# A change to a kernel

A Trainium2 kernel in Tile for eight cores. Each change is traced through the code before it is run; then its result is given, and at the end why.

## The inputs

From the reference program:

~~~python
D_MODEL = 1024
BATCH = 1
SEQ = 1024
DEPTH = 2
N_A = DEPTH // 2
N_B = DEPTH - N_A
HEAD_DIM = 64
MIX_WIDTH = D_MODEL
MEM_LEN = 256
MEM_HEADS = 4
MEM_WIDTH = MEM_HEADS * HEAD_DIM
MAIN_WIDTH = MIX_WIDTH - MEM_WIDTH
POOL_WINDOWS = (2, 4, 8, 16)
POOL_GROUPS = len(POOL_WINDOWS)
POOL_GROUP_DIM = MAIN_WIDTH // POOL_GROUPS
SWA_Q_HEADS = MAIN_WIDTH // HEAD_DIM
SWA_KV_HEADS = 4
SWA_GROUP = SWA_Q_HEADS // SWA_KV_HEADS
KV_WIDTH = 2 * SWA_KV_HEADS * HEAD_DIM
MEM_KV_WIDTH = 2 * MEM_WIDTH
WINDOW = 128
BLOCK = 128
D_FF = 4 * D_MODEL
EPS = 1e-6
kernel_name = "yoco_pool_swa_sink_hybrid"
_drawn_inputs = setup_float32
def setup_float32(seed: int = 0) -> dict:
    key = jax.random.key(0)
    ks = jax.random.split(key, 20)
    f32 = jnp.float32
    def nrm(k, shape, scale):
        return jax.random.normal(k, shape, f32) * scale
    def gain(k, shape):
        return 1.0 + 0.02 * jax.random.normal(k, shape, f32)
    return {
        "x": nrm(ks[0], (BATCH, SEQ, D_MODEL), 1.0),
        "mem": nrm(ks[1], (BATCH, MEM_LEN, D_MODEL), 1.0),
        "norm_mix": gain(ks[2], (DEPTH, D_MODEL)),
        "w_in": nrm(ks[3], (DEPTH, D_MODEL, MIX_WIDTH), D_MODEL ** -0.5),
        "pool_w": nrm(ks[4], (N_A, POOL_GROUPS, POOL_GROUP_DIM, POOL_GROUP_DIM), POOL_GROUP_DIM ** -0.5),
        "pool_scale": gain(ks[5], (N_A, MAIN_WIDTH)),
        "kv_norm": gain(ks[6], (D_MODEL,)),
        "w_kv": nrm(ks[7], (D_MODEL, KV_WIDTH), D_MODEL ** -0.5),
        "k_norm": gain(ks[8], (HEAD_DIM,)),
        "q_norm": gain(ks[9], (N_B, HEAD_DIM)),
        "sinks": nrm(ks[10], (N_B, SWA_Q_HEADS), 0.5),
        "mem_norm": gain(ks[11], (DEPTH, D_MODEL)),
        "w_mem_kv": nrm(ks[12], (DEPTH, D_MODEL, MEM_KV_WIDTH), D_MODEL ** -0.5),
        "mem_q_norm": gain(ks[13], (DEPTH, HEAD_DIM)),
        "mem_k_norm": gain(ks[14], (DEPTH, HEAD_DIM)),
        "w_out": nrm(ks[15], (DEPTH, MIX_WIDTH, D_MODEL), MIX_WIDTH ** -0.5),
        "norm_mlp": gain(ks[16], (DEPTH, D_MODEL)),
        "w_up": nrm(ks[17], (DEPTH, D_MODEL, D_FF), D_MODEL ** -0.5),
        "w_down": nrm(ks[18], (DEPTH, D_FF, D_MODEL), D_FF ** -0.5),
    }
def setup_float32(seed=0):
    import zlib
    import numpy as np
    out = dict(_drawn_inputs(seed))
    spreads = {}
    factors = {'norm_mix': 3.985,
     'pool_scale': 4.198,
     'kv_norm': 8.0,
     'k_norm': 8.0,
     'q_norm': 8.0,
     'sinks': 200.0,
     'mem_norm': 8.0,
     'mem_q_norm': 8.0,
     'mem_k_norm': 8.0,
     'norm_mlp': 2.696}
    for name, (base, spread) in spreads.items():
        noise = np.random.default_rng([zlib.crc32(name.encode()), seed]).standard_normal(out[name].shape)
        drawn = base * np.exp(spread * noise) if base else spread * noise
        out[name] = __import__('jax').numpy.asarray(drawn.astype(out[name].dtype))
    for name, factor in factors.items():
        out[name] = (out[name] * factor).astype(out[name].dtype)
    return out
def setup_inputs():
    return {k: jnp.asarray(v).astype(jnp.bfloat16) for k, v in setup_float32(0).items()}
~~~

## The kernel

This version passes the check below. Parts that the changes do not touch are left out, as marked.

~~~python
from contextlib import ExitStack
from concourse import bass, mybir
from concourse.libnrt import PhysicalAddress
from concourse.replica_groups import get_dma_mask_from_physical, logical_to_physical_core_id
F32 = mybir.dt.float32
F16 = mybir.dt.float16
BF = mybir.dt.bfloat16
ACT = mybir.ActivationFunctionType
OP = mybir.AluOpType
AX = mybir.AxisListType
EPS = 1e-6
NEG = -1.0e30
def input_shard_spec():
    return {
        "w_up": (None, None, "hbm"),
        "w_down": (None, "hbm", None),
        "pool_w": (None, "hbm", None, None),
        "pool_scale": (None, "hbm"),
        "sinks": (None, "hbm"),
    }
def kernel(tc, ins, outs):
    with ExitStack() as es:
        _body(tc, ins, outs, es)
def _body(tc, ins, outs, es):
# ... lines 25 to 32 left out
    def mm_ps(name):
        tag = {"q_ps": "kq", "mk_ps": "kq", "kv_ps": "kq", "s_ps": "mm", "o_ps": "mm", "st_ps": "mm", "ms_ps": "mm",
               "v_ps": "mm", "mv_ps": "mm"}.get(name, "z")
        return ps.tile([128, 512], F32, name=name, tag=tag, bufs=2)
    def tr_ps(name):
        return ps.tile([128, 8, 128], F16, name=name, tag="tr", bufs=2)
# ... lines 39 to 41 left out
    recvs = {(k, b, n): per.tile([128, 512], F16, name=f"rc_{k}{b}{n}") for k in "od" for b in (1, 0) for n in (0, 1)}
    kvo = [per.tile([128, 512], F16, name=f"kvo{b}") for b in range(2)]
    kvr = [per.tile([128, 512], F16, name=f"kvr{b}") for b in range(2)]
    gat = [per.tile([128, 3, 1024], BF, name=f"gat{b}") for b in range(2)]
    NX = 22
    slot = [0]
    wi = [wts.tile([128, 8, 384], BF, name="wi0", tag="wi"), None]
    wq = [wts.tile([128, 8, 128], BF, name="wq0", tag="wq"), None]
    wmk = [wts.tile([128, 8, 2, 128], BF, name="wmk0", tag="wmk0"), wts.tile([128, 8, 2, 128], BF, name="wmk1")]
    wo = [wts.tile([128, 4, 1024], BF, name="wo0", tag="wo"), None]
    wb = wts.tile([128, 4, 384], BF, name="wb")
    grow = cst.tile([32, 128], BF, name="grow")
    grow2 = cst.tile([70, 128], BF, name="grow2")
    G_MIX, G_MEM = (0, 8), (16, 24)
    G_MLP, G_KV, G_PS, G_MQ, G_MK, G_Q, G_K = (32, 40), 48, 56, 96, 98, 100, 101
    act.dma_start(out=grow[0:16, :], in_=ins["norm_mix"][:, :].rearrange("l (c p) -> (l c) p", p=128))
    act.dma_start(out=grow[16:32, :], in_=ins["mem_norm"][:, :].rearrange("l (c p) -> (l c) p", p=128))
    xs = [per.tile([128, 1024], BF, name=f"x{b}", tag=f"xk{b}") for b in range(2)]
    xh = per.tile([32, 1024], BF, name="xh", tag="fin0")
    mem_sb = [per.tile([128, 1024], BF, name=f"mem{c}", tag=f"sb{c}") for c in range(2)]
# ... lines 62 to 68 left out
    ids = cst.tile([128, 8], F32, name="ids")
    gp.iota(ids[:], [[1, 8]], base=0, channel_multiplier=0, allow_small_or_imprecise_dtypes=True)
    par = cst.tile([128, 4, 2], F32, name="par")
    gp.iota(par[:], [[0, 4], [1, 2]], base=0, channel_multiplier=0, allow_small_or_imprecise_dtypes=True)
    idc = cst.tile([128, 2], F32, name="idc")
    eps = cst.tile([128, 1], F32, name="eps")
    gp.memset(eps[:], EPS)
    ident = cst.tile([128, 128], F16, name="ident")
# ... lines 77 to 79 left out
    identb = cst.tile([128, 128], BF, name="identb")
# ... lines 81 to 83 left out
    iot = cst.tile([128, 128], F32, name="iot")
    gp.iota(iot[:], [[1, 128]], base=0, channel_multiplier=-1, allow_small_or_imprecise_dtypes=True)
    tok1 = cst.tile([128, 16], F32, name="tok1")
# ... lines 87 to 95 left out
    sink_raw = cst.tile([128, 6], BF, name="sink_raw")
# ... lines 97 to 102 left out
    def after(d, ins, why):
        tc.add_manual_dep(d.ins, ins.ins.name,
                          mybir.DependencyInfo(mybir.DependencyClass.Sync, mybir.DependencyReason.DATA), reason=why)
    def load(out_, in_):
        depth = ahead[0]
        d = sp.dma_start(out=out_, in_=in_)
        inflight.append(d)
        if gate:
            after(d, gate.pop(), "an exchange goes first")
        if len(inflight) > depth:
            after(d, inflight[-1 - depth], "bounded queue ahead of the exchanges")
    def load_wi(l):
        v = ins["w_in"][l].rearrange("(c p) n -> p c n", p=128)
        if l == 0:
            load(wq[0][:], v[:, :, bass.ds(t_ * 128 + 768, 128)])
            load(wi[l][:], v[:, :, bass.ds(t_ * 384, 384)])
        else:
            wi[1] = wts.tile([128, 8, 384], BF, name="wi1", tag="wi")
            wq[1] = wts.tile([128, 8, 128], BF, name="wq1", tag="wq")
            for i in range(3):
                for a in range(2):
                    load(wi[1][:, :, 128 * i + 64 * a:128 * i + 64 * a + 64], v[:, :, bass.ds(t_ * 384 + 192 * a + 64 * i, 64)])
            load(wq[1][:], v[:, :, bass.ds(t_ * 128 + 768, 128)])
    def load_pair_cols(dst, src):
        v = src.rearrange("(c p) n -> p c n", p=128)
        for a in range(2):
            load(dst[:, :, a, :], v[:, :, bass.ds(t_ * 128 + 256 * a, 128)])
    def load_wo(l):
        v = ins["w_out"][l]
        if l == 1:
            wo[1] = wts.tile([128, 4, 1024], BF, name="wo1", tag="wo")
        if l == 0:
            load(wo[l][:, 0:3, :], v[bass.ds(t_ * 384, 384), :].rearrange("(c p) n -> p c n", p=128))
        else:
            for a in range(2):
                load(wo[l][64 * a:64 * a + 64, 0:3, :], v[bass.ds(t_ * 384 + 192 * a, 192), :].rearrange("(c p) n -> p c n", p=64))
        load(wo[l][:, 3, :], v[bass.ds(t_ * 128 + 768, 128), :])
    wu = [[None] * 8, [None] * 8]
    wd = [[None] * 8, [None] * 8]
    def load_up(l, rng=range(8)):
        v = ins["w_up"][l].rearrange("(c p) n -> p c n", p=128)
        for i in rng:
            wu[l][i] = wts.tile([128, 8, 256], BF, name=f"wu{l}_{i}", tag=f"wu{i}")
            load(wu[l][i][:], v[:, :, 256 * i:256 * i + 256])
    def load_down(l):
        v = ins["w_down"][l].rearrange("(i c p) (a n) -> a i p c n", p=128, c=4, a=2)
        for i in range(8):
            wd[l][i] = wts.tile([128, 4, 512], BF, name=f"wd{l}_{i}", tag=f"wd{i}")
            load(wd[l][i][:], v[i // 4, i % 4])
# ... lines 152 to 162 left out
    def xchg(dst, src, step, exp_ns=1500):
        i = slot[0]
        slot[0] += 1
        for arm in tc.SwitchCoreId([mybir.EngineType.Pool], n=128):
            L = arm.logical
# ... lines 168 to 176 left out
    def kv_send(b):
        i = slot[0]
        slot[0] += 1
        for arm in tc.SwitchCoreId([mybir.EngineType.Pool], n=128):
            L = arm.logical
# ... lines 182 to 193 left out
    def gather(b, n, src):
        i = slot[0]
        slot[0] += 1
        for arm in tc.SwitchCoreId([mybir.EngineType.Pool], n=128):
            L = arm.logical
            base, r = L - L % 8, L % 8
            tgt = logical_to_physical_core_id(base)
            pa = PhysicalAddress.from_phys(tgt)
            if r >= 2 and r % 2 == n:
                hs = slice(512 * n, 512 * n + 512)
                coll[0].remote_dma(gat[b][:, r // 2 - 1, hs], src[:, hs], remote_sem=coll[0].sems[i], pid=pa.pnc,
                                   routing_id=pa.rid, dma_engine_mask=get_dma_mask_from_physical(arm.pa.phys, tgt))
            if r == 0:
                tot = sum(get_dma_mask_from_physical(logical_to_physical_core_id(base + q), tgt).bit_count()
                          for q in range(2 + n, 8, 2))
                coll[0].wait_inc(coll[0].sems[i], tot, acquire=[gat[b][:, :, 512 * n:512 * n + 512]], expected_ns=2000)
    gc1 = cst.tile([128, 32], F32, name="gc1")
    gc2 = cst.tile([128, 70], F32, name="gc2")
    kg = cst.tile([128, 3], F32, name="kg")
    def gain_tables():
        dve.tensor_copy(out=grow2[64:70, 64:128], in_=grow2[64:70, 0:64])
        gt2_ps = ps.tile([128, 128], BF, name="gt2_ps", tag="tr", bufs=2)
        pe.transpose(gt2_ps[:, 0:70], grow2[:], identb[0:70, 0:70])
        dve.tensor_copy(out=gc2[:], in_=gt2_ps[:, 0:70])
        dve.scalar_tensor_tensor(out=kg[:, 0:2], in0=gcol(G_MQ, 2), scalar=0.125, in1=gcol(G_MK, 2),
                                 op0=OP.mult, op1=OP.mult)
        dve.scalar_tensor_tensor(out=kg[:, 2:3], in0=gcol(G_Q, 1), scalar=0.125, in1=gcol(G_K, 1),
                                 op0=OP.mult, op1=OP.mult)
    def gcol(base, cnt):
        return gc1[:, base:base + cnt] if base < 32 else gc2[:, base - 32:base - 32 + cnt]
    def gb(base, n=128, cnt=8):
        return gcol(base, cnt).unsqueeze(2).to_broadcast([128, cnt, n])
    def small(name, n=1):
        return wk.tile([128, n], F32, name=name, tag=name, bufs=4)
    uid = [0]
    def keep(n=1):
        uid[0] += 1
        return cst.tile([128, n], F32, name=f"k{uid[0]}")
    class Stats:
        def __init__(self, n=128):
            self.n, self.ss, self.t = n, keep(2), {}
        def half(self, src, i):
            n = self.n
            junk = wk.tile([128, 512], BF, name="junk", tag="junk", bufs=1)
            act.activation(out=junk[0:n, :], in_=src[:, 512 * i:512 * i + 512], func=ACT.Square, scale=1.0 / 32,
                           accum_out=self.ss[0:n, i:i + 1])
        def full(self, src):
            n = self.n
            junk = wk.tile([128, 1024], BF, name="junkf", tag="part", bufs=2)
            act.activation(out=junk[0:n, :], in_=src[:], func=ACT.Square, scale=1.0 / 32, accum_out=self.ss[0:n, 0:1])
        def close(self, whole=False):
            n = self.n
            ms, ln = self.t["ms"], self.t["ln"] = keep(), keep()
            if whole:
                self.t["ms"] = ms = self.ss[:, 0:1]
            else:
                dve.tensor_tensor(out=ms[0:n, :], in0=self.ss[0:n, 0:1], in1=self.ss[0:n, 1:2], op=OP.add)
            act.activation(out=ln[0:n, :], in_=ms[0:n, :], func=ACT.Ln, bias=eps[0:n, :])
        def need(self, *keys):
            n, ln = self.n, self.t["ln"]
            for key in keys:
# ... lines 255 to 261 left out
                elif key == "dg":
                    et = small("et")
                    dve.tensor_scalar(out=et[:], in0=self.t["ms"][:], scalar1=EPS, scalar2=EPS, op0=OP.add, op1=OP.mult)
                    t = self.t[key] = wk.tile([128, 128], BF, name="dg", tag="dg", bufs=6)
                    dve.tensor_scalar(out=t[:], in0=ident[:], scalar1=et[:], scalar2=None, op0=OP.mult)
        def __getitem__(self, key):
            return self.t[key][0:self.n, :]
    class Transposer:
        def __init__(self, src, n, idn):
            self.src, self.n, self.idn, self.tp = src, n, idn, [None, None]
        def pe(self, hf):
            n = self.n
            tp = self.tp[hf] = ps.tile([128, 4, 128], self.src.dtype, name="tp", tag="tr", bufs=2)
            for c in range(4):
                k = 4 * hf + c
                pe.transpose(tp[:, c, 0:n], self.src[0:n, 128 * k:128 * k + 128], self.idn[0:n, 0:n])
        def evac(self, hf, dst, g0):
            dve.tensor_tensor(out=dst[:, 4 * hf:4 * hf + 4, :], in0=self.tp[hf][:, :, 0:self.n],
                              in1=gb(g0 + 4 * hf, self.n, 4), op=OP.mult)
    def proj_T(dst_ps, wfn, xT, tsl):
        for c in range(8):
            pe.matmul(dst_ps, wfn(c), xT[:, c, tsl], start=(c == 0), stop=(c == 7))
    class KeyNorm:
        def __init__(self, kps, sts, col, dst):
            self.kps, self.sts, self.col, self.dst, self.n = kps, sts, col, dst, 128 * len(sts)
        def square(self):
            self.sq = wk.tile([128, 256], BF, name="ksq", tag="ksq")
            act.activation(out=self.sq[:, 0:self.n], in_=self.kps, func=ACT.Square)
        def mean(self):
            self.mp = mm_ps("ms_ps")
            for i, st in enumerate(self.sts):
                sl = slice(128 * i, 128 * i + 128)
                pe.matmul(self.mp[:, sl], bdo[:], self.sq[:, sl], start=True, stop=False)
                pe.matmul(self.mp[:, sl], onesb[:], st.t["dg"][:], start=False, stop=True)
        def rsqrt(self):
            n = self.n
            self.rk = wk.tile([128, 256], F32, name="rk", tag="rk")
            act.activation(out=self.rk[:, 0:n], in_=self.mp[:, 0:n], func=ACT.Ln)
            act.activation(out=self.rk[:, 0:n], in_=self.rk[:, 0:n], func=ACT.Exp, scale=-0.5)
        def apply(self):
            for a in range(2):
                pr = slice(64 * a, 64 * a + 64)
                dve.scalar_tensor_tensor(out=self.dst[pr, a, :], in0=self.kps[pr], scalar=kg[pr, self.col:self.col + 1],
                                         in1=self.rk[pr, 0:self.n], op0=OP.mult, op1=OP.mult)
    def halves(ap):
        return ap.rearrange("p (x y) -> p x y", y=64)[:, ::3, :]
    class Queries:
        def __init__(self, nt, st):
            self.nt, self.st, self.qps = nt, st, mm_ps("q_ps" if nt > 1 else "q0_ps")
        def proj(self, i, wfn, xT):
            proj_T(self.qps[:, 128 * i:128 * i + 128], wfn, xT, slice(0, 128))
        def square(self):
            n = 128 * self.nt
            self.sq = wk.tile([128, 512], BF, name="qsq", tag="qsq")
            act.activation(out=self.sq[:, 0:n], in_=self.qps[:, 0:n], func=ACT.Square)
        def mean(self):
            n = 128 * self.nt
            self.sp = mm_ps("st_ps")
            pe.matmul(self.sp[:, 0:n], bdo[:], self.sq[:, 0:n], start=True, stop=False)
            pe.matmul(self.sp[:, 0:n], onesb[:], self.st.t["dg"][:].unsqueeze(1).to_broadcast([128, self.nt, 128]),
                      start=False, stop=True)
        def rsqrt(self):
            n = 128 * self.nt
            self.rq = wk.tile([128, 512], F32, name="rq", tag="zr")
            act.activation(out=self.rq[:, 0:n], in_=self.sp[:, 0:n], func=ACT.Ln)
            act.activation(out=self.rq[:, 0:n], in_=self.rq[:, 0:n], func=ACT.Exp, scale=-0.5)
        def apply(self):
            n = 128 * self.nt
            self.qT = wk.tile([128, 512], F16, name="qT", tag="qT", bufs=3)
            dve.tensor_tensor(out=self.qT[:, 0:n], in0=self.qps[:, 0:n], in1=self.rq[:, 0:n], op=OP.mult)
    class Unit:
        def finish_p(self, other=None):
            dve.reciprocal(out=self.sm[:], in_=self.sm[:])
            for a, eng in ((1, other or dve), (0, dve)):
                eng.tensor_scalar(out=self.e[:, a, 0:256], in0=self.e[:, a, 0:256], scalar1=self.sm[:, a:a + 1],
                                  scalar2=None, op0=OP.mult)
        def turn(self):
            self.tp = ps.tile([128, 4, 128], F16, name="ptp", tag="tr", bufs=2)
            for a in range(2):
                for c in range(2):
                    pe.transpose(self.tp[:, 2 * a + c, :], self.e[:, a, 128 * c:128 * c + 128], ident[:])
        def turn_evac(self):
            self.pT = wk.tile([128, 4, 128], F16, name="pT", tag="pT", bufs=3)
            act.copy(out=self.pT[:], in_=self.tp[:])
        def pv(self):
            self.o = mm_ps("o_ps")
            for k in range(4):
                a, c = k // 2, k % 2
                pe.matmul(self.o[:, 0:128], self.values(c, a), self.pT[:, k, :], start=(k == 0), stop=(k == 3))
        def out(self):
            dve.tensor_copy(out=self.dst, in_=self.o[:, 0:128])
    class MemUnit(Unit):
        def __init__(self, l, q, tile_, dst):
            self.l, self.q, self.t, self.dst = l, q, tile_, dst
        def values(self, c, a):
            return mvp[self.l][:, c, 128 * a:128 * a + 128]
        def scores(self):
            self.s = mm_ps("s_ps")
            pe.matmul(self.s[:], self.q.qT[:, 128 * self.t:128 * self.t + 128],
                      mkp[self.l][:].rearrange("p a m -> p (a m)"), start=True, stop=True)
        def logits(self):
            self.s3 = self.s[:].rearrange("p (a m) -> p a m", a=2)
            self.nb = small("mnb", 2)
            dve.tensor_reduce(out=self.nb[:], in_=self.s3, axis=AX.X, op=OP.max, negate=True)
        def exps(self):
            self.e = wk.tile([128, 2, 260], F16, name="se", tag="se", bufs=3)
            self.sm = small("ssm", 2)
            for a in range(2):
                act.activation(out=self.e[:, a, 0:256], in_=self.s3[:, a, :], func=ACT.Exp, bias=self.nb[:, a:a + 1],
                               accum_out=self.sm[:, a:a + 1])
    sbt = [per.tile([128, 2, 260], F32, name=f"sbt{i}", tag=f"sb{i}") for i in range(3)]
    class SwaUnit(Unit):
        def __init__(self, b, i, q, dst):
            self.b, self.i, self.q, self.dst = b, i, q, dst
        def values(self, c, a):
            return (kvr, kvo)[c][self.b][:, 256 + 128 * a:384 + 128 * a]
        def scores(self):
            self.s = mm_ps("s_ps")
            b, qT = self.b, self.q.qT[:, 128 * self.i:128 * self.i + 128]
            pe.matmul(self.s[:, 256:512], qT, kvo[b][:, 0:256], start=True, stop=True)
            pe.matmul(self.s[:, 0:256], qT, kvr[b][:, 0:256], start=True, stop=(b == 0))
            if b == 1:
                pe.matmul(self.s[:, 0:256], onesb[0:1, :], fmr[:].unsqueeze(1).to_broadcast([1, 2, 128]),
                          start=False, stop=True)
        def logits(self):
            s4 = self.s[:].rearrange("p (k a m) -> p a k m", k=2, a=2)
            sb = sbt[self.i]
            self.ng = small("sng", 2)
            for a in range(2):
                dve.tensor_tensor_reduce(out=sb[:, a, 0:256].rearrange("p (k m) -> p k m", k=2), in0=s4[:, a],
                                         in1=bias[:, 2 * self.i + a], scale=-1.0,
                                         scalar=nsink[:, 3 * a + self.i:3 * a + self.i + 1],
                                         op0=OP.add, op1=OP.min, accum_out=self.ng[:, a:a + 1])
        def exps(self):
            sb = sbt[self.i]
            self.e = wk.tile([128, 2, 260], F16, name="se", tag="se", bufs=3)
            self.sm = small("ssm", 2)
            for a in range(2):
                act.activation(out=self.e[:, a, 0:257], in_=sb[:, a, 0:257], func=ACT.Exp, scale=-1.0,
                               bias=self.ng[:, a:a + 1], accum_out=self.sm[:, a:a + 1])
    h = [per.tile([128, 1024], F32, name=f"h{b}") for b in range(2)]
    h16 = [per.tile([128, 1024], F16, name=f"hh{b}") for b in range(2)]
    zT = [per.tile([128, 16, 128], BF, name=f"zT{b}", tag=f"z{b}") for b in range(2)]
    xT_ = [per.tile([128, 8, 128], F16, name=f"xTa{b}") for b in range(2)]
    xK_ = [per.tile([128, 8, 128], F16, name=f"xTk{b}", tag=f"xk{b}") for b in range(2)]
    aT_ = [per.tile([128, 4, 128], F16, name=f"aT{b}") for b in range(2)]
    HS = (slice(0, 512), slice(512, 1024))
    sent, read = {}, {}
    def partial_steps(b, nk, lfn, rfn, key, base, exp_ns, scale=None, per_step=2, late=None):
        part = wk.tile([128, 1024], F16, name="part", tag="part")
        p = [None, None]
        def mms(n, k0):
# ... lines 414 to 417 left out
            if k0 + per_step >= nk:
# ... lines 419 to 428 left out
                else:
                    late.append(add)
        return [lambda n=n, k0=k0: mms(n, k0) for n in range(2) for k0 in range(0, nk, per_step)]
    def sum16(b, key, n):
        dve.tensor_tensor(out=h16[b][:, HS[n]], in0=h[b][:, HS[n]], in1=recvs[key, b, n][:], op=OP.add)
    def sum32(b, key, n):
        if key == "d":
            read[b, n] = gp.tensor_tensor(out=h[b][:, HS[n]], in0=h[b][:, HS[n]], in1=recvs[key, b, n][:], op=OP.add)
            return
        gp.tensor_tensor(out=h[b][:, HS[n]], in0=h[b][:, HS[n]], in1=recvs[key, b, n][:], op=OP.add)
    def out_steps(l, b, base, per_step=2, late=None):
        return partial_steps(b, 4, lambda k: aT_[b][:, k, :], lambda k, n: wo[l][:, k, 512 * n:512 * n + 512], "o", base,
                             (3000, 1500)[l], per_step=per_step, late=late)
# ... lines 442 to 444 left out
        def turn(n):
            tr.pe(n)
            tr.evac(n, xT_[b], G_MLP[l])
            st.half(h16[b], n)
        def last():
            for n in range(2):
                sum32(b, "o", n)
            st.close()
            st.need("rs2")
            mst[b] = st
        return [lambda: sum16(b, "o", 0), lambda: turn(0), lambda: sum16(b, "o", 1), lambda: turn(1), last]
    def up_steps(l, b):
        z = [None]
        def step(i, m):
            if m == 0:
                z[0] = mm_ps("z_ps")
            for c in range(8):
                pe.matmul(z[0][:, 128 * m:128 * m + 128], wu[l][2 * i + m // 2][:, c, 128 * (m % 2):128 * (m % 2) + 128],
                          xT_[b][:, c, :], start=(c == 0), stop=(c == 7))
            if m == 3:
                zr = wk.tile([128, 512], F32, name="zr", tag="zr")
                act.activation(out=zr[:], in_=z[0][:], func=ACT.Relu)
                dve.tensor_tensor(out=zT[b][:, 4 * i:4 * i + 4, :].rearrange("p m t -> p (m t)"),
                                  in0=zr[:], in1=z[0][:], op=OP.mult)
        return [lambda i=i, m=m: step(i, m) for i in range(4) for m in range(4)]
    def down_steps(l, b, late=None):
        return partial_steps(b, 16, lambda k: zT[b][:, k, :],
                             lambda k, n: wd[l][4 * n + k // 4][:, k % 4, :], "d", h[b], (2500, 1500)[l],
                             scale=lambda: mst[b]["rs2"], late=late)
    def run(steps):
        for f in steps:
            f()
    def weave(main, fills):
        for i, f in enumerate(main):
            f()
            run(fills.get(i, []))
    hones = cst.tile([128, 2], BF, name="hones")
# ... lines 482 to 484 left out
    bdo = cst.tile([128, 128], BF, name="bdo")
# ... lines 486 to 488 left out
    onesb = cst.tile([128, 128], BF, name="onesb")
    gp.memset(onesb[:], 1.0)
    mkp = [per.tile([128, 2, 256], F16, name=f"mkp{l}") for l in range(2)]
    mvp = [per.tile([128, 2, 256], F16, name=f"mvp{l}") for l in range(2)]
    for z in (mkp[0], mvp[0]):
        gp.memset(z[:], 0.0)
    memT = [per.tile([128, 8, 256], F16, name=f"memT{l}", tag=f"mT{l}") for l in range(2)]
# ... lines 496 to 498 left out
    xhT = per.tile([128, 8, 32], F16, name="xhT")
    u = [per.tile([128, 384], F16, name=f"u{b}") for b in range(2)]
    uh = per.tile([32, 384], F16, name="uh")
    q0 = {}
    nsink = cst.tile([128, 6], F32, name="nsink")
    bias = cst.tile([128, 6, 2, 128], F32, name="bias")
    def mem_T(l, c):
        tr = Transposer(mem_sb[c], 128, identb)
        for hf in range(2):
            tr.pe(hf)
            tr.evac(hf, memT[l][:, :, 128 * c:128 * c + 128], G_MEM[l])
    def mem_kv_steps(l):
        kn = [None]
        def k():
            kp = mm_ps("mk_ps")
            proj_T(kp[:, 0:256], lambda c: wmk[l][:, c, 0, :], memT[l], slice(0, 256))
            kn[0] = KeyNorm(kp[:, 0:256], mem_st, l, mkp[l])
            kn[0].square()
        def v(mc):
            vp = mm_ps("mv_ps")
            for c in range(8):
                pe.matmul(vp[:, 0:128], memT[l][:, c, 128 * mc:128 * mc + 128], wmk[l][:, c, 1, :],
                          start=(c == 0), stop=(c == 7))
            act.activation(out=halves(mvp[l][:, mc, :]), in_=vp[:, 0:128].rearrange("p (a y) -> p a y", a=2),
                           func=ACT.Copy, scale=mem_st[mc]["rs"])
        def r():
            kn[0].mean()
            kn[0].rsqrt()
        return [k, lambda: v(0), r, lambda: v(1), lambda: kn[0].apply()]
    def x_T(src, n, st, dst):
        tr = Transposer(src, n, identb)
        for hf in range(2):
            tr.pe(hf)
            tr.evac(hf, dst, G_MIX[0])
    def in_proj0(dst, xT, n, st):
        up = mm_ps("u_ps")
        for c in range(8):
            pe.matmul(up[0:n, 0:384], xT[:, c, :], wi[0][:, c, :], start=(c == 0), stop=(c == 7))
        act.activation(out=dst[:], in_=up[0:n, 0:384], func=ACT.Copy, scale=st["rs"])
    dT_, mx_ = {}, {}
    def pool_d(b):
        d = mm_ps("d_ps")
        own, prev = ((pow1, ppr1), (pow0, ppr0))[b]
        spec = ((0, 0, 0, 1), (128, 1, 0, 2), (384, 2, 1, 1))
        for col, ck, j0, nj in spec:
            dst = d[:, col:col + 128 * nj]
            pe.matmul(dst, u[b][:, 128 * ck:128 * ck + 128],
                      own[:, j0:j0 + nj, :].rearrange("p j t -> p (j t)"), start=True, stop=False)
            pe.matmul(dst, uh[:, 128 * ck:128 * ck + 128],
                      prev[:, j0:j0 + nj, :].rearrange("p j t -> p (j t)"), start=False, stop=True)
        dT_[b] = wk.tile([128, 4, 128], F16, name="dT", tag="pT", bufs=3)
        act.copy(out=dT_[b][:].rearrange("p s t -> p (s t)"), in_=d[:])
    def pool_mx(b):
        mx, dT = mm_ps("mx_ps"), dT_[b]
        for oc, ks in enumerate(((0, 1), (0, 1, 2, 3), (2, 3))):
            for i, k in enumerate(ks):
                pe.matmul(mx[:, 128 * oc:128 * oc + 128], wb[:, k, 128 * oc:128 * oc + 128], dT[:, k, :],
                          start=(i == 0), stop=(i == len(ks) - 1))
        dve.tensor_tensor(out=aT_[b][:, 0:3, :], in0=mx[:, 0:384].rearrange("p (c t) -> p c t", c=3),
                          in1=gb(G_PS, 128, 3), op=OP.mult)
    def build_bias():
        btmp = wk.tile([128, 512], F32, name="btmp", tag="zr")
# ... lines 561 to 573 left out
    idf = cst.tile([128, 1], F32, name="idf")
    tf = cst.tile([128, 1], F32, name="tf")
    ng0 = cst.tile([128, 1], F32, name="ng0")
    fm = cst.tile([128, 1], F32, name="fm")
    sfac = cst.tile([128, 1], F32, name="sfac")
    wj = cst.tile([128, 2], F32, name="wj")
    wm = cst.tile([128, 4], F32, name="wm")
    rwj = cst.tile([128, 2], F32, name="rwj")
    rz = cst.tile([128, 2], F32, name="rz")
    tmp2 = cst.tile([128, 48], F32, name="tmp2")
    band_t = wk.tile([128, 256], F32, name="band_t", tag="zr")
    dio = iot[:]
    iot2 = wk.tile([128, 128], F32, name="iot2", tag="zr")
    bands = (band_t[:, 0:128], band_t[:, 128:256])
    fz = cst.tile([128, 1], F32, name="fz")
    cnt = tmp2[:, 0:32].rearrange("p (j t) -> p j t", j=2)
    pow1 = cst.tile([128, 2, 128], F16, name="pow1")
    pow0 = cst.tile([128, 2, 128], F16, name="pow0")
    ppr1 = cst.tile([32, 2, 128], F16, name="ppr1")
    ppr0 = cst.tile([32, 2, 128], F16, name="ppr0")
    fmr = cst.tile([1, 128], BF, name="fmr")
# ... lines 595 to 620 left out
    def band_consts():
        for j in range(2):
            dve.scalar_tensor_tensor(out=bands[j], in0=dio, scalar=wj[:, j:j + 1], in1=ge0[:], op0=OP.is_lt, op1=OP.mult)
            dve.scalar_tensor_tensor(out=pow1[:, j, :], in0=bands[j], scalar=rwj[:, j:j + 1], in1=ident[:],
                                     op0=OP.mult, op1=OP.subtract)
    def band_edge():
        dve.reciprocal(out=cnt, in_=cnt)
        dve.tensor_copy(out=pow0[:, :, 16:128], in_=pow1[:, :, 16:128])
        for j in range(2):
            dve.tensor_tensor(out=cnt[:, j], in0=cnt[:, j], in1=bands[j][:, 0:16], op=OP.mult)
            dve.tensor_tensor(out=pow0[:, j, 0:16], in0=cnt[:, j], in1=ident[:, 0:16], op=OP.subtract)
    for z in (*gat, mkp[1], mvp[1], *kvr, *kvo):
        gp.memset(z[:], 0.0)
    coll.append(es.enter_context(tc.collective(
        replica_groups=[list(range(8))], shared_outs=[*[r[:] for r in recvs.values()], *[q[:] for q in kvr], *[q[:] for q in gat]],
        sems=NX)))
    es.enter_context(tc.manual_schedule(engines={mybir.EngineType.PE, mybir.EngineType.DVE, mybir.EngineType.Activation}))
    gt_ps = ps.tile([128, 128], BF, name="gt_ps", tag="tr", bufs=2)
    pe.transpose(gt_ps[:, 0:32], grow[:], identb[0:32, 0:32])
    dve.tensor_copy(out=gc1[:], in_=gt_ps[:, 0:32])
    for c in range(2):
        mem_T(0, c)
        x_T(xs[1 - c], 128, xst[1 - c], xT_[1 - c])
    for c in range(2):
        mem_st[c].full(mem_sb[c])
        mem_st[c].close(True)
        mem_st[c].need("rs", "dg")
        xst[1 - c].full(xs[1 - c])
        xst[1 - c].close(True)
        xst[1 - c].need("rs", "dg")
    x_T(xh, 32, sth, xhT)
    sth.full(xh)
    sth.close(True)
    sth.need("rs")
    mk = mem_kv_steps(0)
    mk[0]()
    band_consts()
    for b in (1, 0):
        q0[b] = Queries(1, xst[b])
        q0[b].proj(0, lambda c: wq[0][:, c, :], xT_[b])
        q0[b].square()
    mk[2]()
    gain_tables()
    mk[4]()
    for b in (1, 0):
        q0[b].mean()
        q0[b].rsqrt()
        q0[b].apply()
    m0 = {b: MemUnit(0, q0[b], 0, aT_[b][:, 3, :]) for b in (1, 0)}
    mk[1]()
    mk[3]()
    in_proj0(u[1], xT_[1], 128, xst[1])
    in_proj0(uh, xhT, 32, sth)
    m0[1].scores()
    m0[0].scores()
    m0[1].logits()
    m0[1].exps()
    band_edge()
    m0[0].logits()
    in_proj0(u[0], xT_[0], 128, xst[0])
    m0[1].finish_p()
    m0[1].turn()
    m0[1].turn_evac()
    pool_d(1)
    m0[0].exps()
    m0[1].pv()
    m0[1].out()
    pool_mx(1)
    pool_d(0)
    m0[0].finish_p()
    m0[0].turn()
    m0[0].turn_evac()
    adds = []
    op1, op0 = out_steps(0, 1, xs[1], 4, adds), out_steps(0, 0, xs[0], 4, adds)
    op1[0]()
    m0[0].pv()
    m0[0].out()
    pool_mx(0)
    op1[1]()
    run(adds)
    op0[0]()
    gate.extend([sent["o", 1, 1]] * 2)
    load_up(0, range(4, 8))
    load_down(0)
    op0[1]()
    wkv = wts.tile([128, 8, 2, 128], BF, name="wkv", tag="wmk0")
    ahead[0] = 4
    load_pair_cols(wkv, ins["w_kv"])
    load_wi(1)
    load_pair_cols(wmk[1], ins["w_mem_kv"][1])
    load_wo(1)
    ahead[0] = 2
    P, V, A, G, D, X = "pe", "dve", "act", "pool", "dma", "net"
    ops = []
    class Op:
        def __init__(self, eng, dur, fn, deps, bufs, rel, lag):
            self.eng, self.dur, self.fn, self.bufs, self.rel, self.lag = eng, dur, fn, bufs, rel, lag
            self.deps = [d for d in deps if d is not None]
            self.end, self.n = None, len(ops)
            for q in bufs:
                q.ops.append(self)
            ops.append(self)
    def op(eng, dur, fn, deps=(), bufs=(), rel=0.0, lag=0.15):
        return Op(eng, dur, fn, deps, bufs, rel, lag)
    class Buf:
        def __init__(self, tag):
            self.tag, self.ops, self.live = tag, [], False
    def schedule(limits, t0):
        tail = {o: 0.0 for o in ops}
        for o in reversed(ops):
            for d in o.deps:
                tail[d] = max(tail[d], tail[o] + o.dur + d.lag)
        free = dict(t0)
        rot = {k: [] for k in limits}
        left, order = list(ops), []
        def start(o):
            t = o.rel
            if o.eng != X:
                t = max(t, free[o.eng])
            for d in o.deps:
                if d.end is None:
                    return None
                t = max(t, d.end + (d.lag if d.eng != o.eng else 0.0))
            for q in o.bufs:
                if not q.live:
                    r = rot[q.tag]
                    if len(r) >= limits[q.tag]:
                        for u in r[-limits[q.tag]].ops:
                            if u.end is None:
                                return None
                            t = max(t, u.end + 0.1)
            return t
        while left:
            cand = [(start(o), o) for o in left]
            cand = [c for c in cand if c[0] is not None]
            assert cand, [(o.eng, o.n) for o in left][:20]
            best = {}
            for t, o in cand:
                k = o.eng if o.eng != X else o.n
                best[k] = min(best.get(k, 1e9), t)
            e = min(best, key=lambda k: best[k])
            t, o = max((c for c in cand if (c[1].eng if c[1].eng != X else c[1].n) == e and c[0] <= best[e] + 0.05),
                       key=lambda c: tail[c[1]])
            for q in o.bufs:
                if not q.live:
                    q.live = True
                    rot[q.tag].append(q)
            o.t, o.end = t, t + o.dur
            if o.eng != X:
                free[o.eng] = o.end
            left.remove(o)
            order.append(o)
        for o in sorted(order, key=lambda o: (o.t, o.n)):
            if o.fn:
                o.fn()
        return max(o.end for o in ops)
    NET = 2.6
    def exchange(ev, send, wait=NET):
        s = op(G, 0.5, send, [ev])
        return s, op(X, wait, None, [s], lag=0.1)
    class Row:
        pass
    rows_ = {}
    W = {}
    def partial(l, b, key, nk, per, lfn, rfn, mdeps, scale, base, h_prev, arrive):
        part, pb = [None], Buf("part")
        res = []
        for n in range(2):
            pt, tb, prev = [None], Buf("z"), None
            for k0 in range(0, nk, per):
                def mm(n=n, k0=k0, pt=pt):
                    if k0 == 0:
                        pt[0] = mm_ps("po")
                    for k in range(k0, k0 + per):
                        pe.matmul(pt[0][:], lfn(k), rfn(k, n), start=(k == 0), stop=(k == nk - 1))
                prev = op(P, 0.263 * per, mm, [prev, *mdeps(k0, n)], [tb])
            hs = HS[n]
            def evac(n=n, pt=pt, hs=hs):
                if part[0] is None:
                    part[0] = wk.tile([128, 1024], F16, name="part", tag="part")
                sent[key, b, n] = act.activation(out=part[0][:, hs], in_=pt[0][:], func=ACT.Copy,
                                                 scale=1.0 if scale is None else mst[b]["rs2"])
                if key == "o" and (b, n) in read:
                    after(sent[key, b, n], read[b, n], "the peer may write the receive buffer again")
            def addr(n=n, hs=hs):
                dve.tensor_tensor(out=h[b][:, hs], in0=base[:, hs], in1=part[0][:, hs], op=OP.add)
            sc = [scale] if scale is not None else []
            ev = op(A, 0.57, evac, [prev, *sc, h_prev[n]] if key == "o" else [prev, *sc], [tb, pb])
            snd, rcv = exchange(ev, lambda n=n, hs=hs: xchg(recvs[key, b, n][:], part[0][:, hs], lambda r: r ^ 1, 1500))
            pb.ops.append(snd)
            ad = op(V, 0.62, addr, [ev, h_prev[n]], [pb])
            res.append((rcv, ad))
        return res
    def mlp_in(l, b, got):
        st, tr = Stats(), Transposer(h16[b], 128, ident)
        xts, sqs, hs_ = [], [], []
        for n in range(2):
            rcv, ad = got[n]
            s16 = op(V, 0.62, lambda n=n: sum16(b, "o", n), [rcv, ad])
            tb = Buf("tr")
            tp = op(P, 0.27, lambda n=n: tr.pe(n), [s16], [tb])
            xts.append(op(V, 0.62, lambda n=n: tr.evac(n, xT_[b], G_MLP[l]), [tp], [tb]))
            sqs.append(op(A, 0.62, lambda n=n: st.half(h16[b], n), [s16]))
            hs_.append(op(G, 1.12, lambda n=n: sum32(b, "o", n), [s16]))
        def close():
            st.close()
            st.need("rs2")
            mst[b] = st
        return xts, op(A, 0.6, close, sqs), hs_
    def up(l, b, xts):
        mult, last = [], [None] * 8
        for i in range(4):
            z, zb, rb, zr, prev = [None], Buf("z"), Buf("zr"), [None], None
            for m in range(4):
                def mm(i=i, m=m, z=z):
                    if m == 0:
                        z[0] = mm_ps("z_ps")
                    for c in range(8):
                        pe.matmul(z[0][:, 128 * m:128 * m + 128],
                                  wu[l][2 * i + m // 2][:, c, 128 * (m % 2):128 * (m % 2) + 128],
                                  xT_[b][:, c, :], start=(c == 0), stop=(c == 7))
                prev = last[2 * i + m // 2] = op(P, 0.53, mm, [prev, *xts, W["u", l, 2 * i + m // 2]], [zb])
            def relu(z=z, zr=zr):
                zr[0] = wk.tile([128, 512], F32, name="zr", tag="zr")
                act.activation(out=zr[0][:], in_=z[0][:], func=ACT.Relu)
            def mul(i=i, z=z, zr=zr):
                dve.tensor_tensor(out=zT[b][:, 4 * i:4 * i + 4, :].rearrange("p m t -> p (m t)"),
                                  in0=zr[0][:], in1=z[0][:], op=OP.mult)
            r = op(A, 0.5, relu, [prev], [zb, rb])
            mult.append(op(V, 0.62, mul, [r], [zb, rb]))
        return mult, last
    def down(l, b, mult, rs2, h_prev):
        used = {}
        def mdeps(k0, n):
            return [mult[k0 // 4], W["d", l, 4 * n + k0 // 4]]
        n0 = len(ops)
        res = partial(l, b, "d", 16, 2, lambda k: zT[b][:, k, :], lambda k, n: wd[l][4 * n + k // 4][:, k % 4, :],
                      mdeps, rs2, h[b], h_prev, None)
        mms = [o for o in ops[n0:] if o.eng == P]
        return res, [mms[8 * n + 2 * q + 1] for n in range(2) for q in range(4)]
    def at(t):
        return op(X, 0.0, None, rel=t, lag=0.0)
    def load_ops(key, l, uses):
        vu = ins["w_up"][l].rearrange("(c p) n -> p c n", p=128)
        vd = ins["w_down"][l].rearrange("(i c p) (a n) -> a i p c n", p=128, c=4, a=2)
        for i in range(8):
            def go(i=i):
                if key == "u":
                    wu[l][i] = wts.tile([128, 8, 256], BF, name=f"wu{l}_{i}", tag=f"wu{i}")
                    load(wu[l][i][:], vu[:, :, 256 * i:256 * i + 256])
                else:
                    wd[l][i] = wts.tile([128, 4, 512], BF, name=f"wd{l}_{i}", tag=f"wd{i}")
                    load(wd[l][i][:], vd[i // 4, i % 4])
            W[key, l, i] = op(D, 1.8, go, [uses[i]], lag=1.6)
    T0 = 41.0
    for i in range(8):
# ... lines 877 to 879 left out
    def late_consts():
        dve.tensor_scalar(out=nsink[:], in0=sink_raw[:], scalar1=-1.0, scalar2=None, op0=OP.mult)
        for i in range(3):
            dve.tensor_copy(out=sbt[i][:, :, 256], in_=nsink[:].rearrange("p (a i) -> p i a", a=2)[:, i])
# ... lines 884 to 889 left out
    for c in range(2):
        trm = Transposer(mem_sb[c], 128, identb)
        for hf in range(2):
            tb = Buf("tr")
            tp = op(P, 0.27, lambda trm=trm, hf=hf: trm.pe(hf), (), [tb])
            mts.append(op(V, 0.62, lambda trm=trm, hf=hf, c=c: trm.evac(hf, memT[1][:, :, 128 * c:128 * c + 128], G_MEM[1]),
                          [tp], [tb]))
    lc = op(V, 0.5, late_consts, mts)
    bb, bst = Buf("zr"), {}
    def bias_prep():
        bst["t"] = wk.tile([128, 512], F32, name="btmp", tag="zr")
        dist = bst["t"][:, 0:256].rearrange("p (k m) -> p k m", k=2)
        gp.iota(dist, [[-128, 2], [-1, 128]], base=128, channel_multiplier=1, allow_small_or_imprecise_dtypes=True)
    def bias_mask():
        dist = bst["t"][:, 0:256].rearrange("p (k m) -> p k m", k=2)
        mask = bst["t"][:, 256:512].rearrange("p (k m) -> p k m", k=2)
        m2 = bias[:, 0]
        dve.tensor_scalar(out=mask, in0=dist, scalar1=0.0, scalar2=NEG, op0=OP.is_lt, op1=OP.mult)
        dve.tensor_scalar(out=m2, in0=dist, scalar1=128.0, scalar2=NEG, op0=OP.is_ge, op1=OP.mult)
        dve.tensor_tensor(out=mask, in0=mask, in1=m2, op=OP.add)
        dve.tensor_scalar(out=dist, in0=dist, scalar1=sfac[:], scalar2=None, op0=OP.mult)
    def bias_head(i, a):
        dist = bst["t"][:, 0:256].rearrange("p (k m) -> p k m", k=2)
        mask = bst["t"][:, 256:512].rearrange("p (k m) -> p k m", k=2)
        sl = 2.0 ** (-8.0 * (i + 3 * a + 1) / 12.0)
        dve.scalar_tensor_tensor(out=bias[:, 2 * i + a], in0=dist, scalar=sl, in1=mask, op0=OP.mult, op1=OP.add)
# ... lines 916 to 923 left out
    st1 = [Stats(), Stats()]
    def front(b, got, free_xT, free_xK):
        st, tr, dst, f = st1[b], Transposer(h16[b], 128, ident), kvo[b], {}
        xk, xt, sqs, s32 = [], [], [], []
        for n in range(2):
            s16 = op(V, 0.62, lambda n=n: sum16(b, "d", n), got[n])
            tb = Buf("tr")
            tp = op(P, 0.27, lambda n=n: tr.pe(n), [s16], [tb])
            xk.append(op(V, 0.62, lambda n=n: tr.evac(n, xK_[b], G_KV), [tp], [tb]))
            xt.append(op(V, 0.62, lambda n=n: tr.evac(n, xT_[b], G_MIX[1]), [tp, *free_xT], [tb]))
            sqs.append(op(A, 0.62, lambda n=n: st.half(h16[b], n), [s16]))
            s32.append(op(G, 1.12, lambda n=n: sum32(b, "d", n), [s16]))
        cl = op(A, 0.5, st.close, sqs)
        dg = op(V, 0.3, lambda: st.need("dg"), [cl])
        kb, vb, mb, qb, sb = Buf("kq"), Buf("mm"), Buf("mm"), Buf("kq"), Buf("mm")
        def kproj():
            f["kp"] = mm_ps("kv_ps")
            proj_T(f["kp"][:, 0:128], lambda c: wkv[:, c, 0, :], xK_[b], slice(0, 128))
            f["kn"] = KeyNorm(f["kp"][:, 0:128], [st], 2, dst[:, 0:256].rearrange("p (a t) -> p a t", a=2))
        def vproj():
            f["vp"] = mm_ps("v_ps")
            for c in range(8):
                pe.matmul(f["vp"][:, 0:128], xK_[b][:, c, :], wkv[:, c, 1, :], start=(c == 0), stop=(c == 7))
        def vput():
            st.need("rs")
            act.activation(out=halves(dst[:, 256:512]), in_=f["vp"][:, 0:128].rearrange("p (a y) -> p a y", a=2),
                           func=ACT.Copy, scale=st["rs"])
        def qproj(j):
            if "q" not in f:
                f["q"] = Queries(4, st)
            f["q"].proj(j, (lambda c: wi[1][:, c, 128 * j:128 * j + 128]) if j < 3 else (lambda c: wq[1][:, c, :]), xT_[b])
        k = op(P, 0.53, kproj, [*xk, W["kv"]], [kb])
        ksq = op(A, 0.25, lambda: f["kn"].square(), [k], [kb])
        v = op(P, 0.53, vproj, [*xk, W["kv"]], [vb])
        km = op(P, 0.13, lambda: f["kn"].mean(), [ksq, dg], [mb])
        kr = op(A, 0.6, lambda: f["kn"].rsqrt(), [km], [mb])
        ka = op(V, 0.55, lambda: f["kn"].apply(), [kr], [kb])
        vp = op(A, 0.4, vput, [v, cl], [vb])
        snd, rcv = exchange(ka, lambda: kv_send(b))
        snd.deps.append(vp)
        qp = None
        for j in (3, 0, 1, 2):
            qp = op(P, 0.53, lambda j=j: qproj(j), [*xt, W["i"], qp], [qb])
        qs = op(A, 0.5, lambda: f["q"].square(), [qp], [qb])
        qm = op(P, 0.53, lambda: f["q"].mean(), [qs, dg], [sb])
        zb = Buf("zr")
        qr = op(A, 1.2, lambda: f["q"].rsqrt(), [qm], [sb, zb])
        qa = op(V, 0.62, lambda: f["q"].apply(), [qr], [qb, zb])
        return f, qp, ka, vp, rcv, qa, s32
    mk = {}
    def mem_k():
        kp = mm_ps("mk_ps")
        proj_T(kp[:, 0:256], lambda c: wmk[1][:, c, 0, :], memT[1], slice(0, 256))
        mk["kn"] = KeyNorm(kp[:, 0:256], mem_st, 1, mkp[1])
    def mem_v(mc):
        vp = mk[mc] = mm_ps("mv_ps")
        for c in range(8):
            pe.matmul(vp[:, 0:128], memT[1][:, c, 128 * mc:128 * mc + 128], wmk[1][:, c, 1, :], start=(c == 0), stop=(c == 7))
    def mem_vput(mc):
        act.activation(out=halves(mvp[1][:, mc, :]), in_=mk[mc][:, 0:128].rearrange("p (a y) -> p a y", a=2),
                       func=ACT.Copy, scale=mem_st[mc]["rs"])
    kb, mb = Buf("kq"), Buf("mm")
    k = op(P, 1.05, mem_k, [*mts, W["mk"]], [kb])
    k = op(A, 0.36, lambda: mk["kn"].square(), [k], [kb])
    k = op(P, 0.27, lambda: mk["kn"].mean(), [k], [mb])
    k = op(A, 0.7, lambda: mk["kn"].rsqrt(), [k], [mb])
    mka = op(V, 0.8, lambda: mk["kn"].apply(), [k], [kb])
    mva = []
    for mc in range(2):
        vb = Buf("mm")
        v = op(P, 0.53, lambda mc=mc: mem_v(mc), [*mts, W["mk"]], [vb])
        mva.append(op(A, 0.3, lambda mc=mc: mem_vput(mc), [v], [vb]))
    def unit(w, f, qa, kdeps, vdeps):
        sb, eb, tb, pb, ob = Buf("mm"), Buf("se"), Buf("tr"), Buf("pT"), Buf("mm")
        swa = isinstance(w, SwaUnit)
        def scores():
            w.q = f["q"]
            w.scores()
        s = op(P, 0.55 if swa else 0.27, scores, [qa, *kdeps], [sb])
        lg = op(V, 0.85 if swa else 0.62, w.logits, [s, lc, *bh], [sb])
        ex = op(A, 1.0, w.exps, [lg], [eb] if swa else [sb, eb])
        fi = op(V, 0.62, w.finish_p, [ex], [eb])
        tu = op(P, 0.27, w.turn, [fi], [eb, tb])
        te = op(A, 0.5, w.turn_evac, [tu], [tb, pb])
        pv = op(P, 0.27, w.pv, [te, *vdeps], [pb, ob])
        return op(V, 0.22, w.out, [pv], [ob])
    FT = {}
    def attention(b, got, free_xT):
        f, qp, ka, vp, rcv, qa, s32 = front(b, got, free_xT, ())
        FT[b] = (f, ka, vp, rcv, qa)
        outs_ = [unit(MemUnit(1, None, 3, aT_[b][:, 3, :]), f, qa, [mka], mva)]
        for i in range(3):
            outs_.append(unit(SwaUnit(b, i, None, aT_[b][:, i, :]), f, qa, [ka, rcv], [vp, rcv]))
        got_o = partial(1, b, "o", 4, 2, lambda k: aT_[b][:, k, :], lambda k, n: wo[1][:, k, 512 * n:512 * n + 512],
                        lambda k0, n: [*outs_, wo_in], None, h[b], s32, None)
        xts, rs, hp = mlp_in(1, b, got_o)
        for o in xts:
            o.deps.append(qp)
        return xts, rs, hp
    fin = [per.tile([128, 1024], BF, name=f"fin{b}", tag=f"mT{b}") for b in range(2)]
    def finish(b, got):
        for n in range(2):
            def go(n=n):
                dve.tensor_tensor(out=fin[b][:, HS[n]], in0=h[b][:, HS[n]], in1=recvs["d", b, n][:], op=OP.add)
                gather(b, n, fin[b])
                if n == 1:
                    store(b)
            op(V, 0.62, go, got[n])
    def store(b):
        r0 = 512 * (1 - b)
        sp.dma_start(out=out[0, r0:r0 + 128, :], in_=fin[b][:])
        sp.dma_start(out=out[0, r0 + 128:r0 + 512, :].rearrange("(g p) d -> p g d", p=128), in_=gat[b][:])
    y1, rt1, hq1 = attention(1, d1, [ul1[7]])
    y0, rt0, hq0 = attention(0, d0, [ul0[7]])
    mv1, _ = up(1, 1, y1)
    e1, _ = down(1, 1, mv1, rt1, hq1)
    finish(1, e1)
    mv0, _ = up(1, 0, y0)
    e0, _ = down(1, 0, mv0, rt0, hq0)
    finish(0, e0)
    end = schedule({"z": 2, "kq": 2, "mm": 2, "tr": 2, "zr": 2, "se": 3, "pT": 3, "part": 2}, {e: T0 for e in (P, V, A, G, D)})
    if True:
        print("SCHED end", end)
        for o in sorted(ops, key=lambda o: o.t):
            if o.eng == P:
                print("%.2f %.2f %d %s" % (o.t, o.end, o.n, o.fn.__qualname__.split(".")[-1]))
~~~

## The check

Each version is built for the chip and then run in the instruction-level simulator with its race detector on. The run must end, and the outputs must be finite and agree with the reference within bounds. A version can fail by a data race, a semaphore race, a deadlock, NaN or inf, wrong values, a read of memory that it has not written, or a refusal by the build. The simulator fills memory that was never written with NaN and refuses most reads of bytes that still belong to an earlier tile. Tile gives a tile its slot at its first write; tiles of one tag take their slots in the order in which the code first writes them, while other ready work may be reordered; a deadlock over slots is found when the kernel is built. The race detector takes semaphore waits and drains, with what follows from them, as order. Queue order serves between TensorE's matmuls and transposes, except in the row-tile case below; on another engine it does not order a compute instruction's write after an earlier compute instruction's read, whatever the distance. It also counts as data races, when nothing orders them, two engines on one PSUM bank and 32-partition quadrant, reads included; two matmuls from different row tiles of one tiling mode into one bank and quadrant; and two Pool instructions in which different Q7 cores both read or both write the same 16 partitions, the cores being counted from each operand's start partition. A wait on an engine's compute instruction covers its earlier compute instructions. Most reads of SBUF or PSUM bytes last written under another tensor's name are refused, padding included.

## Change 1, to the kernel above

~~~diff
--- before.py
+++ after.py
@@ -716,7 +716,7 @@
         def __init__(self, eng, dur, fn, deps, bufs, rel, lag):
             self.eng, self.dur, self.fn, self.bufs, self.rel, self.lag = eng, dur, fn, bufs, rel, lag
             self.deps = [d for d in deps if d is not None]
-            self.end, self.n = None, len(ops)
+            self.end, self.n, self.soft = None, len(ops), []
             for q in bufs:
                 q.ops.append(self)
             ops.append(self)
@@ -728,7 +728,7 @@
     def schedule(limits, t0):
         tail = {o: 0.0 for o in ops}
         for o in reversed(ops):
-            for d in o.deps:
+            for d in o.deps + o.soft:
                 tail[d] = max(tail[d], tail[o] + o.dur + d.lag)
         free = dict(t0)
         rot = {k: [] for k in limits}
@@ -1038,7 +1038,10 @@
     mv1, _ = up(1, 1, y1)
     e1, _ = down(1, 1, mv1, rt1, hq1)
     finish(1, e1)
+    after_a = [o for o in ops if o.eng == P][-1]
+    n0 = len(ops)
     mv0, _ = up(1, 0, y0)
+    ops[n0].soft.append(after_a)
     e0, _ = down(1, 0, mv0, rt0, hq0)
     finish(0, e0)
     end = schedule({"z": 2, "kq": 2, "mm": 2, "tr": 2, "zr": 2, "se": 3, "pT": 3, "part": 2}, {e: T0 for e in (P, V, A, G, D)})
~~~

### Trace

1. Hunks, in order.
   - `Op.__init__` gains `self.soft = []`.
   - The `tail` loop in `schedule` walks `o.deps + o.soft`; `start()` is unaltered.
   - After `finish(1, e1)`, `after_a` becomes the last PE op so far, and the first op of `up(1, 0, y0)` gets `soft=[after_a]`.
   - No tile, bank, semaphore or index is named. Only priorities move, so only the emission order does.

2. Is the bookkeeping sound? `n0 = len(ops)` is taken before `up`, whose first `op(...)` call is the i=0, m=0 matmul, so `ops[n0]` is a PE op. `finish` makes only `op(V, ...)`, so `after_a` is the last matmul of `down(1, 1)`. In `partial`, n is the outer loop, which makes it n=1, k0=14. Its index is below n0, so the reversed walk has the final `tail[ops[n0]]` before passing it on. No error arises.

3. Numbers for the new tail. `ops[n0]` is followed by 3 matmuls (0.68 each with lag), relu 0.65, mul 0.77, 8 down steps (5.44), evac 0.72, send 0.65, net 2.75 and finish about 0.7: roughly 13.7. So `tail[after_a]` becomes about 14.4. The n=0, k0=14 matmul of the same `down(1, 1)` has no such edge: evac, send, net and finish give about 4.8.

4. The boost runs back through `prev`. At k0=0, n=1 holds 7·0.68 + 14.4 ≈ 19.2 and n=0 holds about 9.6. Formerly the halves were symmetric, and `max` over `left` took the first created, n=0. Now n=1 wins wherever both are ready.

5. Can the two "z" slots stall this? `up(1, 1)` holds i=0 and i=1. When mult[0] frees a slot, up i=2 has the larger tail. For the next slot, up i=3 has 2.04+0.65+0.77+0.68+0.68 = 4.82 over the boosted base, against 4.76 for n=1 k0=0: up goes first, narrowly. After mult[2], n=1 takes the slot; n=0 gets one only after a further release. No dead end is met, and n=1 leads through k0=0, 6 and 14. Once b=0's attention is ready, `up(1, 0)` at about 13.7 also outranks n=0.

6. Could weights hold n=1 back? It needs `W["d", 1, 4..7]`. Those loads depend on layer 0 uses partly in lines left out; eight at 1.8 are about 14.4, and a whole attention and `up(1, 1)` lie between. The boost also raises these loads. A late load is improbable, not excluded.

7. Does `partial` tolerate n=1 first? `if part[0] is None` allocates at whichever evac comes first. `recvs` is keyed by `key, b, n`, slot numbers are per call, and every core runs the same order. That part holds.

8. Does `finish` tolerate it? Each op depends only on `got[n]`. Ops are emitted by `sorted(order, key=lambda o: (o.t, o.n))`. With n=1's matmuls finished some 4 earlier, its receive and add end earlier and its V op has the smaller t. Its `go` then runs first: it writes `fin[1][:, 512:1024]`, calls `gather(1, 1, ...)`, and, by `if n == 1: store(b)`, emits `sp.dma_start(out=..., in_=fin[b][:])`.

9. Who has written `fin[1][:, 0:512]` by then? Only `go` with n=0 does, and it is emitted later. Tile therefore sees a read followed by a write and orders the write after the store. `fin[1]` carries tag `mT1`, the slot of `memT[1]`, so that half still holds the earlier tile's bytes. The DMA reads 1024 columns with only 512 written. `gat[1]` is also read before the n=0 half is acquired, which is a second fault, met later on the same queue.

10. Other shared state. `sbt[i]` serves both b without a Buf, so b=0's logits must be emitted after b=1's exps. The boost favours b=1, and b=0 starts a layer 0 down pass (about 8.4) behind. "ssm" and "sng" with 4 slots see at most three live units through "se". `read[b, n]` still precedes its `sent`, because `h_prev[n]` is a dependency of the "o" evac. These close. The semaphore count stays 16+2+4 = 22 = NX.

11. Forecast: the soft edge attaches only to the n=1 half, so the halves of `down(1, 1)` swap, and `store(1)` reads half of `fin[1]` before its first write. That read should be refused first. The remaining doubt is whether late weight loads restore the n=0 order.

Verdict before the run: it reads memory that it has not written, or goes out of bounds (chance of passing: 9 in 100).

### Result

The version read memory that it had not written, or went out of bounds.

~~~text
concourse.bass_interp.WorkerFailure: Worker process crashed during simulation: 1 (exit code 1), 2 (exit code 1), 3 (exit code 1), 6 (exit code 1)
Worker 1 raised RuntimeError: Attempt to read data for sbuf tensor fin1_1733 (id: 166) accessed memory that's potentially conflicting with
- memT1_234 (line 495, id: 72)
(The other workers' errors are in this exception's `raised`, and on stderr.)
~~~

## Trying a fix

Step 9 found this fault: `fin1_1733` (id 166) is `fin[1]`, and `memT1_234` (id 72, line 495) is `memT[1]`, both under tag `mT1`. `store(1)` must follow both halves. Counting emitted halves in `finish` supplies that for both blocks and leaves the soft edge whole.

~~~diff
--- before.py
+++ after.py
@@ -1023,9 +1023,11 @@
     fin = [per.tile([128, 1024], BF, name=f"fin{b}", tag=f"mT{b}") for b in range(2)]
     def finish(b, got):
+        done = []
         for n in range(2):
             def go(n=n):
                 dve.tensor_tensor(out=fin[b][:, HS[n]], in0=h[b][:, HS[n]], in1=recvs["d", b, n][:], op=OP.add)
                 gather(b, n, fin[b])
-                if n == 1:
+                done.append(n)
+                if len(done) == 2:
                     store(b)
             op(V, 0.62, go, got[n])
~~~

The store is now emitted after both additions and both gathers in either order, so it waits for all of `fin[b]` and both acquired halves of `gat[b]`. The schedule does not move, and the 22 exchange slots and the tiles stay as they were. Every core emits the halves in one order, so slots still match. What remains is a second fault of the new order, such as the shared `sbt` tiles, that the crash hid; this seems unlikely. Chance of passing: 86 in 100.

The patched version passed the check.

The pass confirms that the early store was the fault and that the new order of the halves brings no second one that the check finds; a chip was not tried. The patch cures it: the store follows both additions and both gathers whichever half comes first. It adds no order between the halves and keeps the whole change. A dependency of the n=1 addition on the n=0 one in `finish` would also do.

## Why change 1 failed

The deciding rule comes from the code: a callback that uses both halves has to be emitted after both, and emission follows `sorted(order, key=lambda o: (o.t, o.n))`, where each V op of `finish` depends on `got[n]` alone. Before the change the halves of `down(1, 1)` had equal tails, and `max` kept the first created; that tie was the protection.

By the code, a chip would send stale bytes to `out`. Not run.

The trace in hindsight. Steps 8 and 9 decided it. The tails recount: 13.7, 14.4, 4.8, about 19.1 and 9.6, and step 5's comparison is 4.81 against 4.73 before its rounding to 4.82 and 4.76.

Step 10 is false in `"ssm" and "sng" with 4 slots see at most three live units through "se"`: "sng" is made in `logits`, whose op holds only `[sb]`, before `exps` takes "se", so "se" does not bound it.

Step 6 rested on left-out loads; the result shows that they did not restore n=0 first. Step 9's second fault, `gat[1]` stored before the n=0 half's `wait_inc` is declared, was not reached; the patched version lacks it, as its store is emitted after both calls of `gather`.

To carry over. When a change alters priorities in a scheduler that also fixes emission order, check every callback keyed on "last index" (here `if n == 1: store(b)`) for something that keeps it after the earlier indices, such as a dependency or a count of those emitted, since a tie in priority may be all that ordered them.
